# A change to a kernel

A Trainium2 kernel in Tile. Each change is traced through the code before it is run; then its result is given, and at the end why.

## The inputs

From the reference program:

~~~python
D_MODEL = 2048
BATCH = 1
SEQ = 512
DEPTH = 1
MIX_WIDTH = D_MODEL
ATTN_WIDTH = MIX_WIDTH // 2
DELTA_WIDTH = MIX_WIDTH - ATTN_WIDTH
ATTN_HEAD_DIM = 64
N_ATTN_HEADS = ATTN_WIDTH // ATTN_HEAD_DIM
N_KV_HEADS = N_ATTN_HEADS // 4
GQA_GROUP = N_ATTN_HEADS // N_KV_HEADS
WINDOW = 128
ATTN_BLOCK = 128
NEG_INF = -1e30
N_BUCKETS = 32
MAX_DISTANCE = 128
DELTA_HEAD_DIM = 128
N_DELTA_HEADS = DELTA_WIDTH // DELTA_HEAD_DIM
CONV_WIDTH = 4
CHUNK = 64
D_FF = 4 * D_MODEL
DN_ALPHA = (2.0 * DEPTH) ** 0.25
DN_BETA = (8.0 * DEPTH) ** -0.25
LN_EPS = 1e-5
RMS_EPS = 1e-6
COL_ATTN_Q = N_ATTN_HEADS * ATTN_HEAD_DIM
COL_ATTN_KV = N_KV_HEADS * ATTN_HEAD_DIM
COL_DELTA_QKV = 3 * DELTA_WIDTH
COL_DELTA_SCALAR = N_DELTA_HEADS
COL_DELTA_Z = DELTA_WIDTH
N_IN_COLS = COL_ATTN_Q + 2 * COL_ATTN_KV + COL_DELTA_QKV + 2 * COL_DELTA_SCALAR + COL_DELTA_Z
kernel_name = "hymba_swa_sink_gdn_deepnorm"
_drawn_inputs = setup_inputs
def setup_inputs(seed: int = 0) -> dict:
    key = jax.random.key(seed)
    ks = jax.random.split(key, 16)
    f32 = jnp.float32
    x = jax.random.normal(ks[0], (BATCH, SEQ, D_MODEL), f32)
    w_in = jax.random.normal(ks[1], (DEPTH, D_MODEL, N_IN_COLS), f32) * D_MODEL ** -0.5
    conv_w = jax.random.normal(ks[2], (DEPTH, CONV_WIDTH, 1, COL_DELTA_QKV), f32) * CONV_WIDTH ** -0.5
    a_log = jnp.log(jax.random.uniform(ks[3], (DEPTH, N_DELTA_HEADS), f32, 1.0, 16.0))
    dt = jnp.exp(jax.random.uniform(ks[4], (DEPTH, N_DELTA_HEADS), f32, math.log(1e-3), math.log(1e-1)))
    dt_bias = dt + jnp.log(-jnp.expm1(-dt))
    delta_norm_w = 1.0 + 0.02 * jax.random.normal(ks[5], (DEPTH, DELTA_HEAD_DIM), f32)
    attn_sinks = 0.5 * jax.random.normal(ks[6], (DEPTH, N_ATTN_HEADS), f32)
    rel_bias = 0.5 * jax.random.normal(ks[7], (N_BUCKETS, N_ATTN_HEADS), f32)
    w_o = jax.random.normal(ks[8], (DEPTH, MIX_WIDTH, D_MODEL), f32) * (MIX_WIDTH ** -0.5 * DN_BETA)
    ln1_g = 1.0 + 0.02 * jax.random.normal(ks[9], (DEPTH, D_MODEL), f32)
    ln1_b = 0.02 * jax.random.normal(ks[10], (DEPTH, D_MODEL), f32)
    w_up = jax.random.normal(ks[11], (DEPTH, D_MODEL, D_FF), f32) * D_MODEL ** -0.5
    w_down = jax.random.normal(ks[12], (DEPTH, D_FF, D_MODEL), f32) * (D_FF ** -0.5 * DN_BETA)
    ln2_g = 1.0 + 0.02 * jax.random.normal(ks[13], (DEPTH, D_MODEL), f32)
    ln2_b = 0.02 * jax.random.normal(ks[14], (DEPTH, D_MODEL), f32)
    return {"x": x, "w_in": w_in, "conv_w": conv_w, "a_log": a_log, "dt_bias": dt_bias,
            "delta_norm_w": delta_norm_w, "attn_sinks": attn_sinks, "rel_bias": rel_bias,
            "w_o": w_o, "ln1_g": ln1_g, "ln1_b": ln1_b, "w_up": w_up, "w_down": w_down,
            "ln2_g": ln2_g, "ln2_b": ln2_b}
def setup_inputs(seed=0):
    import zlib
    import numpy as np
    out = dict(_drawn_inputs(seed))
    spreads = {}
    factors = {'delta_norm_w': 8.0,
     'attn_sinks': 32.018,
     'ln1_g': 2.673,
     'ln1_b': 2.728,
     'ln2_g': 7.702,
     'ln2_b': 7.738,
     'rel_bias': 4.371}
    for name, (base, spread) in spreads.items():
        noise = np.random.default_rng([zlib.crc32(name.encode()), seed]).standard_normal(out[name].shape)
        drawn = base * np.exp(spread * noise) if base else spread * noise
        out[name] = __import__('jax').numpy.asarray(drawn.astype(out[name].dtype))
    for name, factor in factors.items():
        out[name] = (out[name] * factor).astype(out[name].dtype)
    return out
~~~

## The kernel

This version passes the check below. Parts that the changes do not touch are left out, as marked.

~~~python
import math
from collections import deque
from contextlib import ExitStack
import concourse.bass as bass
import concourse.tile as tile
from concourse import mybir
from concourse._compat import with_exitstack
F32 = mybir.dt.float32
F32R = mybir.dt.float32r
I32 = mybir.dt.int32
AF = mybir.ActivationFunctionType
ALU = mybir.AluOpType
PSUM = bass.MemoryType.PSUM
DRAM = bass.MemoryType.DRAM
P = 128
S = 512
D = 2048
KT = D // P
TT = S // P
NH = 16
HD = 64
NKV = 4
NDH = 8
FF = 8192
ALPHA = 2.0 ** 0.25
RMS_EPS = 1e-6
LN_EPS = 1e-5
QCOL = 0
KCOL = 1024
VCOL = 1280
DQCOL = 1536
DKCOL = 2560
DVCOL = 3584
ABCOL = 4608
ZCOL = 4624
LEVS = (4, 5)
BS = 16
REP = 384
NREP = 32
FIRST = (0, 3, 4, 2, 1, 5, 6)
ORDER = (0, 3, 4, 6, 2, 1, 5)
PAIR = {0: ("a", (0, 0, 1)), 3: ("e", (0, 0, 1)), 4: ("f", (1, 1, 1)), 6: ("f", (0, 1, 1)),
        2: ("a", (0, 1, -1)), 1: ("a", (1, 1, -1)), 5: ("a", (1, 0, 1))}
LONE = {0: ("a", (0, 0, 1)), 1: ("d", (1, 1, -1)), 2: ("a", (1, 0, 1), (1, 1, -1), (0, 1, -1)),
        3: ("e", (0, 0, 1)), 4: ("f", (1, 1, 1)), 5: ("d", (1, 0, 1)), 6: ("f", (0, 1, 1))}
FINISH = ("AAAA", "AAAA", "AAAA", "ABDD")
@with_exitstack
def hymba_layer(ctx: ExitStack, tc: tile.TileContext, i, out, dbg=None):
    nc = tc.nc
    x, w_in, w_o, w_up, w_down = i["x"], i["w_in"], i["w_o"], i["w_up"], i["w_down"]
    const = ctx.enter_context(tc.tile_pool(name="const", bufs=1))
    small = ctx.enter_context(tc.tile_pool(name="small", bufs=2))
    mm = ctx.enter_context(tc.tile_pool(name="mm", bufs=4, space=PSUM))
    aux = ctx.enter_context(tc.tile_pool(name="aux", bufs=4, space=PSUM))
    dram = ctx.enter_context(tc.tile_pool(name="dram", bufs=1, space=DRAM))
    actp = ctx.enter_context(tc.tile_pool(name="actp", bufs=8))
    fp = None
    def slot(pool):
        return pool.tile([P, 2048], F32R, tag="F" if pool is fp else "slot", name="slot")
    def halves(t):
        return t.rearrange("p (a k s) -> p a k s", a=2, k=2)
    def op_view(t):
        return t.rearrange("p (a k s) -> p a k s", a=2, k=4)
    def act_tiles():
        hs, ls = [], []
        for _ in range(8):
            v = halves(slot(actp))
            hs += [v[:, 0, 0, :], v[:, 0, 1, :]]
            ls += [v[:, 1, 0, :], v[:, 1, 1, :]]
        return hs, ls
    xH, xL = act_tiles()
    resp = ctx.enter_context(tc.tile_pool(name="resp", bufs=1, side="right"))
    mix = resp.tile([P, KT, S], F32, name="mix")
    y = mix.rearrange("p k s -> p (k s)").rearrange("p (t d) -> p t d", t=TT)
    wp = ctx.enter_context(tc.tile_pool(name="wp", bufs=2, side="right"))
    def bank(name):
        return aux.tile([P, 512], F32, tag="aux", name=name)
    def mmbank(name):
        return mm.tile([P, 512], F32, tag="mm", name=name)
    def v3(ap):
        return ap.rearrange("p (t c) -> p t c", t=TT)
    def mul3(ps, wh, wl, xh, xl, start, stop, more=False):
        for a, b, first, last in ((wh, xh, start, False), (wh, xl, False, False), (wl, xh, False, stop)):
            nc.tensor.matmul(ps, a, b, start=first, stop=last, skip_group_check=more)
    def split(hi, lo, src):
        nc.scalar.activation(hi, src, AF.Copy)
        nc.vector.tensor_tensor(out=lo, in0=src, in1=hi.bitcast(F32), op=ALU.subtract)
    class Stream:
        def __init__(self, pool, raws, cuts):
            kinds = ("raw", "T", "W")
            self.loads, self.free, self.live = ({k: deque() for k in kinds} for _ in range(3))
            self.ops, self.ready = deque(), deque()
            self.raws, self.last, self.n_cut, self.n_op = {}, {}, 0, 0
            self.cut_free, self.used, self.kept = deque(), [], None
            self.base = pool.tile([P, raws, 1024], F32, name="raws", bufs=1)
            self.free["raw"].extend(self.base[:, j, :] for j in range(raws))
            self.n_raw = raws
            self.room(pool.tile([P, cuts, 2048], F32R, name="cuts", bufs=1))
        def room(self, t):
            self.cut_free.extend(t[:, j, :] for j in range(t.shape[1]))
        def block(self, *srcs, tag="raw", gate=0):
            key = len(self.last)
            self.last[key] = None
            self.loads[tag].append((key, srcs, gate))
            return key
        def add(self, keys, make=None, dst=None, then=None):
            for k in keys:
                self.last[k] = self.n_op
            self.ops.append((keys, make, dst, then))
            self.n_op += 1
        def load(self, tag):
            live, loads, free = self.live[tag], self.loads[tag], self.free[tag]
            while live and self.last[live[0][0]] < self.n_cut:
                free.append(live.popleft()[1])
            if not loads or loads[0][2] > self.n_cut:
                return False
            other = self.loads[{"raw": "W", "W": "raw"}.get(tag, tag)]
            ahead = bool(other) and other[0][0] < loads[0][0]
            if tag == "raw" and ahead:
                return False
            if not free:
                raw, pairs = self.free["raw"], self.free["W"]
                if tag == "W" and not ahead and len(raw) == self.n_raw:
                    raw.clear()
                    free.extend(self.base[:, j:j + 2, :] for j in range(0, self.n_raw, 2))
                elif tag == "raw":
                    pair = next((t for t in pairs if t is not self.kept), None)
                    if pair is not None:
                        self.free["W"] = deque(t for t in pairs if t is not pair)
                        free.extend(pair[:, j, :] for j in range(2))
            if not free:
                return False
            key, srcs, _ = loads.popleft()
            tok = free.popleft()
            if tag == "W":
                raw = tok
                nc.sync.dma_start(raw, srcs[0])
            else:
                a = srcs[0].shape[1]
                raw = tok.rearrange("p (a b) -> p a b", a=a)
                n = 1024 // a // len(srcs)
                for j, src in enumerate(srcs):
                    nc.sync.dma_start(raw[:, :, j * n:(j + 1) * n], src)
            self.raws[key] = raw
            live.append((key, tok))
            return True
        def cut(self):
            if not self.ops:
                return False
            keys, make, dst, then = self.ops[0]
            if any(k not in self.raws for k in keys) or (dst is None and not self.cut_free):
                return False
            self.ops.popleft()
            src = [self.raws[k] for k in keys]
            src = make(*src) if make else src[0]
            tok = None
            if callable(dst):
                dst = dst()
            if dst is None:
                tok = self.cut_free.popleft()
                if len(src.shape) == 4:
                    v = tok.rearrange("p (h k n c) -> p h k n c", h=2, k=2, n=2)
                    split(v[:, 0], v[:, 1], src)
                    v = tok.rearrange("p (h k c) -> p h k c", h=2, k=2)
                else:
                    v = tok.rearrange("p (h a b) -> p h a b", h=2, a=src.shape[1])
                    split(v[:, 0], v[:, 1], src)
                dst = v[:, 0], v[:, 1]
            else:
                split(*dst, src)
            if then:
                what, nxt_ = then
                to = src
                if len(src.shape) == 4:
                    to, nxt_, kh = self.raws[keys[0]], *nxt_
                    to = to[:, :, kh * 512:(kh + 1) * 512]
                    nxt_ = nxt_[:, :, kh * 512:(kh + 1) * 512]
                if what == "add":
                    nc.gpsimd.dma_start(to, nxt_, accum_op=ALU.add)
                else:
                    nc.sync.dma_start(to, nxt_)
            self.ready.append((*dst, tok))
            self.n_cut += 1
            return True
        def pump(self):
            while self.load("raw") or self.load("T") or self.load("W") or self.cut():
                pass
        def get(self, n=1):
            self.cut_free.extend(t for t in self.used if t is not None)
            self.used = []
            out = []
            for _ in range(n):
                self.pump()
                hi, lo, tok = self.ready.popleft()
                self.used.append(tok)
                out.append((hi, lo))
            self.pump()
            return out if n > 1 else out[0]
    def rows_cols(src, r0, c0, n_rows, n_cols):
        return src[r0:r0 + n_rows, c0:c0 + n_cols].rearrange("(k p) c -> p k c", p=P)
    ws = Stream(wp, 4, 2)
    def rsqrt(yy, xx, n):
        iv = small.tile([P, n], I32, tag=f"rs_i{n}", name="rs_i")
        nc.vector.tensor_scalar(out=iv, in0=xx.bitcast(I32), scalar1=1, scalar2=None,
                                op0=ALU.logical_shift_right)
        nc.vector.tensor_scalar(out=iv, in0=iv, scalar1=-1, scalar2=0x5F3759DF,
                                op0=ALU.mult, op1=ALU.add)
        t = small.tile([P, n], F32, tag=f"rs_t{n}", name="rs_t")
        cur = iv.bitcast(F32)
        for _ in range(3):
            nc.vector.scalar_tensor_tensor(out=t, in0=cur, scalar=-0.5, in1=cur,
                                           op0=ALU.mult, op1=ALU.mult)
            nc.vector.tensor_tensor(out=t, in0=t, in1=xx, op=ALU.mult)
            nc.vector.scalar_tensor_tensor(out=yy, in0=t, scalar=1.5, in1=cur,
                                           op0=ALU.add, op1=ALU.mult)
            cur = yy
    fronts, chains = deque(), deque()
    def tick():
        for q in (fronts, chains):
            while q:
                try:
                    next(q[0])
                    break
                except StopIteration:
                    q.popleft()
    eye = const.tile([P, P], F32, name="eye")
    nc.sync.dma_start(eye, i["eye"])
    ident = eye
    pca = ExitStack()
    consta = pca.enter_context(tc.tile_pool(name="consta", bufs=1))
    xld = ExitStack()
    xlp = xld.enter_context(tc.tile_pool(name="xlp", bufs=4))
    xr = x.rearrange("(t p) d -> p t d", p=P)
    xcs = {}
    def load_x(c):
        xc = xlp.tile([P, TT, 256], F32, tag="xc", name="xc")
        nc.sync.dma_start(xc, xr[:, :, c * 256:(c + 1) * 256])
        xcs[c] = xc
    def x_tile(kt):
        xc = xcs[kt // 2]
        k0 = (kt % 2) * P
        ps = bank("ps_xt")
        for t in range(TT):
            nc.tensor.transpose(ps[:, t * P:(t + 1) * P], xc[:, t, k0:k0 + P], ident)
        split(xH[kt], xL[kt], ps)
# ... lines 246 to 252 left out
    def proj(before=None, ticks=1):
        pss = [mmbank(f"pj{f}") for f in range(2)]
        for u in range(4):
            for k in range(4):
                kt = u * 4 + k
                if before is not None:
                    before(kt)
                if k == 0:
                    hi, lo = ws.get()
                for f in range(2):
                    fs = slice(f * P, (f + 1) * P)
                    mul3(pss[f], hi[:, k, fs], lo[:, k, fs], xH[kt], xL[kt],
                         kt == 0, kt == KT - 1)
                for _ in range(ticks):
                    tick()
        return pss
    load_x(0)
    ws.load("raw")
    load_x(1)
    load_x(2)
    rep = dram.tile([NH, (NREP + 1) * REP], F32, name="rep")
    rel = xlp.tile([33, NH], F32, tag="rel", name="rel", bufs=1)
    hot = xlp.tile([33, REP], F32, tag="hot", name="hot", bufs=1)
    def load_bias():
        nc.sync.dma_start(rel[0:32, :], i["rel"])
        nc.sync.dma_start(hot, i["hot"])
        nc.vector.tensor_scalar(out=rel[0:32, :], in0=rel[0:32, :], scalar1=-1.0, scalar2=None,
                                op0=ALU.mult)
        nc.vector.memset(rel[32:33, :], 1e30)
    def make_bias():
        ps = bank("ps_vec")
        nc.tensor.matmul(ps[0:NH, 0:REP], rel, hot, start=True, stop=True)
        vec = xlp.tile([NH, REP], F32, tag="vec", name="vec", bufs=1)
        nc.vector.tensor_copy(vec, ps[0:NH, 0:REP])
        nc.gpsimd.dma_start(rep.rearrange("h (r m) -> h r m", m=REP)[:, 0:NREP, :],
                            vec.unsqueeze(1).broadcast_to([NH, NREP, REP]))
    def load_bias_of(dst, h):
        for q0 in range(0, P, NREP):
            o = P - 1 - q0
            src = rep[h, o:o + NREP * (REP - 1)].rearrange("(q m) -> q m", m=REP - 1)
            nc.gpsimd.dma_start(dst[q0:q0 + NREP, :], src[:, 0:256])
    def first_x(kt):
        if kt == 0:
            for k in range(3):
                x_tile(k)
        if kt % 2 == 0 and kt // 2 + 3 < 8:
            load_x(kt // 2 + 3)
        if kt + 3 < KT:
            x_tile(kt + 3)
        if kt == 8:
            load_bias()
        if kt == 12:
            make_bias()
# ... lines 306 to 308 left out
    cvp = cv.enter_context(tc.tile_pool(name="cvp", bufs=2))
    pat = ExitStack()
    at = pat.enter_context(tc.tile_pool(name="at", bufs=2))
    kd = at.tile([P, NKV, S], F32, name="kd", bufs=1)
    vt = at.tile([P, TT, 2, P], F32, name="vt", bufs=1)
    for f in range(2):
        nc.scalar.activation(kd[0:64, 2 * f, :], kps[f][0:64, :], AF.Copy)
        nc.scalar.activation(kd[64:128, 2 * f + 1, :], kps[f][64:128, :], AF.Copy)
        nc.gpsimd.dma_start(kd[64:128, 2 * f, :], kd[0:64, 2 * f, :])
        nc.gpsimd.dma_start(kd[0:64, 2 * f + 1, :], kd[64:128, 2 * f + 1, :])
    cst = consta.tile([P, 6, P], F32, name="cst")
    nc.sync.dma_start(cst, i["cst"])
    triu, negm = cst[:, 0, :], cst[:, 1, :]
    lev = {l: cst[:, 2 + n, :] for n, l in enumerate(LEVS)}
    eyes = cst[0:64, 4:6, :].rearrange("p a b -> p (a b)").rearrange("p (i c) -> p i c", i=BS)
    ones = consta.tile([P, P], F32, name="ones")
    nc.vector.memset(ones, 1.0)
    convw = consta.tile([P, 24, 4], F32, name="convw")
    nc.sync.dma_start(convw, i["conv"])
    lnT = const.tile([P, 2, KT], F32, name="lnT")
    nc.sync.dma_start(lnT, i["ln1T"])
    dnw = consta.tile([P, 1], F32, name="dnw")
    nc.sync.dma_start(dnw, i["dnw"])
    nc.vector.tensor_scalar(out=dnw, in0=dnw, scalar1=0.5, scalar2=None, op0=ALU.mult)
    rows = consta.tile([P, 3, 16], F32, name="rows")
    nc.sync.dma_start(rows, i["rows"].partition_broadcast(P))
    sink, dtb, alog = rows[:, 0, :], rows[:, 1, 0:8], rows[:, 2, 0:8]
    nsink = consta.tile([P, NH], F32, name="nsink")
    nc.vector.tensor_scalar(out=nsink, in0=sink, scalar1=-1.0, scalar2=None, op0=ALU.mult)
    negA = consta.tile([P, 8], F32, name="negA")
    nc.scalar.activation(negA, alog, AF.Exp)
    nc.vector.tensor_scalar(out=negA, in0=negA, scalar1=-1.0, scalar2=None, op0=ALU.mult)
    beta = consta.tile([P, TT, 8], F32, name="beta")
    G_c = consta.tile([P, TT, 8], F32, name="G_c")
    eG = consta.tile([P, TT, 8], F32, name="eG")
    eL = consta.tile([P, TT, 8], F32, name="eL")
    eD = consta.tile([P, TT, 8], F32, name="eD")
    grow = dram.tile([TT * 8, P], F32, name="grow")
    def ab_front():
        wab = at.tile([P, KT, 16], F32, tag="pT", name="wab")
        nc.sync.dma_start(wab, w_in[:, ABCOL:ABCOL + 16].rearrange("(k p) c -> p k c", p=P))
        whl = at.tile([P, KT, 2, 16], F32R, tag="pT", name="whl")
        split(whl[:, :, 0, :], whl[:, :, 1, :], wab)
# ... lines 352 to 357 left out
        abT = at.tile([32, S], F32, tag="vf", name="abT")
# ... lines 359 to 363 left out
        ab = at.tile([P, TT, 16], F32, name="ab", bufs=1)
# ... lines 365 to 370 left out
        def stile(name):
            return at.tile([P, TT, 8], F32, tag="s_" + name, name=name, bufs=1)
# ... lines 373 to 375 left out
        ey = stile("ey")
        nc.vector.scalar_tensor_tensor(out=ey, in0=xa, scalar=-1.0, in1=xa, op0=ALU.mult, op1=ALU.min)
        nc.scalar.activation(ey, ey, AF.Exp)
        yield
# ... lines 380 to 397 left out
        gflat = g_c.rearrange("p t h -> p (t h)")
        nc.tensor.matmul(psG[:, 0:32], triu, gflat, start=True, stop=True)
        nc.tensor.matmul(psG[:, 32:64], ones, gflat, start=True, stop=True)
        gfl = G_c.rearrange("p t h -> p (t h)")
        nc.vector.tensor_copy(gfl, psG[:, 0:32])
# ... lines 403 to 410 left out
        gT = at.tile([32, P], F32, name="gT", bufs=1)
        nc.vector.tensor_copy(gT, psr[0:32, 0:P])
        nc.gpsimd.dma_start(grow, gT)
        yield
    fronts.append(ab_front())
    vps = proj()
    def v_front(vps):
        vfs = []
        for f in range(2):
            vf = at.tile([P, S], F32, tag="vf", name="vf")
# ... lines 421 to 430 left out
    def attend(f, ps_q):
        e = f // 2
        vf_, vh = e // 2, (e % 2) * 64
        qT = at.tile([P, S], F32, tag="qT", name="qT")
        nc.scalar.activation(qT, ps_q, AF.Copy, scale=-0.125)
        nmax, ssum, esk, lg, pT, bias = ([None] * 2 for _ in range(6))
        for a in range(2):
            h = 2 * f + a
            bias[a] = at.tile([P, 256], F32, tag="bias", name="bias")
            load_bias_of(bias[a], h)
            nmax[a] = small.tile([P, TT], F32, tag="nmax", name="nmax")
            ssum[a] = small.tile([P, TT], F32, tag="ssum", name="ssum")
            esk[a] = small.tile([P, TT], F32, tag="esk", name="esk")
            lg[a] = at.tile([P, TT, 256], F32, tag="lg", name="lg")
            pT[a] = at.tile([P, TT, 2, P], F32, tag="pT", name="pT")
# ... lines 446 to 515 left out
    ch = pd.enter_context(tc.tile_pool(name="ch", bufs=2))
    H2 = range(2)
    tri = dram.tile([2, P, TT * P], F32, name="tri")
    inv = dram.tile([2, P, TT * P], F32, name="inv")
    def diagonal(m, a, t):
        v = m[a, 0, t * P:t * P + 1]
        return bass.AP(v.tensor, v.offset, [[BS * TT * P + BS, P // BS], [TT * P, BS], [1, BS]])
    def t2(tag, name, bufs=None):
        return ch.tile([P, TT, P], F32, tag=tag, name=name, bufs=bufs)
    def conv_silu2(ps, wi, tag, bufs):
        acc = cvp.tile([P, S], F32, tag="acc", name="acc")
        nc.scalar.activation(acc, ps, AF.Copy, scale=convw[:, wi, 3:4])
        for j in (1, 2, 3):
            nc.vector.scalar_tensor_tensor(
                out=acc[:, j:], in0=ps[:, :S - j], scalar=convw[:, wi, 3 - j:4 - j],
                in1=acc[:, j:], op0=ALU.mult, op1=ALU.add)
        th = cvp.tile([P, S], F32, tag="th", name="th")
        nc.scalar.activation(th, acc, AF.Tanh, scale=0.5)
        s2 = cvp.tile([P, S], F32, tag=tag, name="s2", bufs=bufs)
        nc.vector.scalar_tensor_tensor(out=s2, in0=th, scalar=1.0, in1=acc, op0=ALU.add, op1=ALU.mult)
        return s2
    def transposed(src, name):
        ps = bank(name)
        for t in range(TT):
            nc.tensor.transpose(ps[:, t * P:(t + 1) * P], src[:, t * P:(t + 1) * P], ident)
        return ps
    def sumsq(acc, src):
        for t in range(TT):
            jk = ch.tile([P, P], F32, tag="jk", name="jk")
            nc.scalar.activation(jk, src[:, t, :], AF.Square, accum_out=acc[:, t:t + 1])
    def col(t, a, c):
        return c[:, t, a:a + 1]
    def front(role, st, pss, pr):
# ... lines 549 to 568 left out
        if role == 1:
            ssk = st["ss"][:, 1, :, :].rearrange("p a t -> p (a t)")
            nc.vector.tensor_scalar(out=ssk, in0=ssk, scalar1=4 * RMS_EPS, scalar2=None, op0=ALU.add)
            rk = small.tile([P, 2, TT], F32, tag="rk", name="rk")
            rkf = rk.rearrange("p a t -> p (a t)")
            rsqrt(rkf, ssk, 8)
            ink = small.tile([P, 2, TT], F32, tag="ink", name="ink")
# ... lines 576 to 579 left out
            c1 = small.tile([P, TT, 2], F32, tag="c1", name="c1")
            c2 = small.tile([P, TT, 2], F32, tag="c2", name="c2")
            n1 = small.tile([P, TT, 2], F32, tag="n1", name="n1")
            n2 = small.tile([P, TT, 2], F32, tag="n2", name="n2")
# ... lines 584 to 591 left out
    def delta(pr, st):
        heads = [2 * pr, 2 * pr + 1]
        qT, kT, _ = st["s2"]
# ... lines 595 to 629 left out
        def masked(a, l):
            bl = t2("bl", "bl", 2)
            nc.gpsimd.tensor_tensor(out=bl, in0=B[a], in1=lev[l].unsqueeze(1).broadcast_to([P, TT, P]),
                                    op=ALU.mult)
            return bl
# ... lines 635 to 638 left out
        Nb = ch.tile([2 * TT * nb_, BS, BS], F32, tag="Nb", name="Nb", bufs=1)
        X = ch.tile([2 * TT * nb_, BS, BS], F32, tag="X", name="X", bufs=1)
# ... lines 641 to 648 left out
        for j in range(BS - 1):
            n, k = BS - 1 - j, j + 1
            d = ch.tile([2 * TT * nb_, n, k], F32, tag="dX", name="dX", bufs=1)
# ... lines 652 to 672 left out
        for l in LEVS:
            s = 1 << l
            nb = P // (2 * s)
            Z = [None] * 2
            for a in H2:
# ... lines 678 to 682 left out
                Z[a] = ch.tile([P, TT, 64], F32, tag="Z", name="Z")
# ... lines 684 to 700 left out
        Z = [None] * 2
        for a in H2:
# ... lines 703 to 710 left out
            Z[a] = ch.tile([P, TT, 64], F32, tag="Z", name="Z")
# ... lines 712 to 721 left out
        so = small.tile([P, 2, TT], F32, tag="so", name="so")
        o_sb = [t2("B", "o_sb") for _ in H2]
        St = [ch.tile([P, P], F32, tag="St", name="St") for _ in H2]
        for t in range(TT):
            tok = slice(t * P, (t + 1) * P)
            pss, R = [None] * 2, [None] * 2
            for a in H2:
# ... lines 729 to 734 left out
                R[a] = ch.tile([P, P], F32, tag="R", name="R")
# ... lines 736 to 741 left out
            for a in H2:
                nc.tensor.matmul(pss[a][:, 256:384], DT[a][:, t, :], R[a], start=True, stop=True)
                v1[a] = ch.tile([P, P], F32, tag="v1", name="v1")
                nc.scalar.activation(v1[a], pss[a][:, 256:384], AF.Copy, scale=col(t, a, n1 if t else c1))
                if t < TT - 1:
                    v2[a] = ch.tile([P, P], F32, tag="v2", name="v2")
# ... lines 748 to 774 left out
        ro = small.tile([P, 2, TT], F32, tag="ro", name="ro")
# ... lines 776 to 790 left out
    for pr in range(4):
        st = {"s2": [None] * 3, "K": [None] * 2, "V": [None] * 2,
              "ss": small.tile([P, 2, 2, TT], F32, tag="ss", name="ss")}
# ... lines 794 to 801 left out
        def temp():
            t = temps[-1]
            return [t[:, j].rearrange("p (k c) -> p k c", k=4) for j in range(2)]
        def plus(name, p, q, out=None):
            if out is None:
                out = temp()[("t1", "t2").index(name)]
            eng = nc.gpsimd if name in pool else nc.vector
            eng.tensor_tensor(out=out, in0=p, in1=q, op=ALU.add)
            t_[name] = out
            return out
        def make_t3(w22, w12, w11):
            plus("t1", w12, w11)
            return plus("t3", w22, w12, out=w12)
        def block(i_, j):
            return ws.block(blk(i_, j))
        def t2(w):
            return plus("t2", w, t_["t1"])
        def t4(w):
            return plus("t4", w, t_["t2"], out=t_["t2"])
# ... lines 821 to 839 left out
    CHAIN = {0: ("add", (0, 1)), 4: ("add", (1, 1)), 2: ("add", (1, 0)), 3: ("load", (1, 1)), 6: ("add", (0, 1))}
    def chained_pair(blks, gate=0):
        keys = [(ws.block(b(0, 0)), ws.block(b(1, 0), tag="T", gate=gate)) for b in blks]
        for m in ORDER:
            for (kx, ky), b in zip(keys, blks):
                then = CHAIN.get(m)
                ws.add([ky if m in (3, 6, 1) else kx], then=then and (then[0], b(*then[1])))
    def chained_wide(g, j):
        v = w_down.rearrange("r (c b) p e -> r b p c e", b=2)
        def both(i_, n):
            return v[2 * g + i_, n, :, j:j + 2, :]
        kx, ky = ws.block(both(0, 0), tag="W"), ws.block(both(1, 0), tag="W")
        for m in ORDER:
            for kh in range(2):
                then = CHAIN.get(m)
                ws.add([ky if m in (3, 6, 1) else kx],
                       lambda t, kh=kh: t.rearrange("p n (k c) -> p k n c", k=4)[:, 2 * kh:2 * kh + 2],
                       then=then and (then[0], (both(*then[1]), kh)))
    def up_block(kk, c):
        return lambda i_, j: w_up[kk + 2 * i_, 2 * c + j].rearrange("p (k c) -> p k c", k=4)
    def down_block(g, j):
        return lambda i_, n: w_down[2 * g + i_, 2 * j + n].rearrange("p (k c) -> p k c", k=4)
# ... lines 862 to 864 left out
    for pr in range(4):
# ... lines 866 to 869 left out
        for a in H2:
            kt = 8 + 2 * pr + a
            th = cvp.tile([P, S], F32, tag="th", name="th")
            nc.scalar.activation(th, zps[a], AF.Tanh, scale=0.5)
            zs = cvp.tile([P, S], F32, tag="acc", name="zs")
# ... lines 875 to 881 left out
    tq = ctx.enter_context(tc.tile_pool(name="tq", bufs=1))
    tqt = tq.tile([P, 2, 1024], F32, tag="T", name="tqt")
    temps.append(tqt)
    ws.free["T"].extend(tqt[:, j, :] for j in range(2))
    fp = ctx.enter_context(tc.tile_pool(name="fp", bufs=1))
    sb1 = ctx.enter_context(tc.tile_pool(name="sb1", bufs=2))
    sb2s = ExitStack()
    sb2 = sb2s.enter_context(tc.tile_pool(name="sb2", bufs=4))
    xts = ExitStack()
    xt = xts.enter_context(tc.tile_pool(name="xt", bufs=2, side="right"))
# ... lines 892 to 894 left out
    st1 = const.tile([P, TT, 4, 6], F32, name="st1")
    mv1 = const.tile([P, TT, 2], F32, name="mv1")
    rs1 = const.tile([P, TT], F32, name="rs1")
    epst = const.tile([P, 1], F32, name="epst")
    nc.vector.memset(epst, LN_EPS)
    def norm_stats(st, mv, rs, t):
        nc.vector.bn_aggr(out=mv[:, t, :], in_=st[:, t, :, :].rearrange("p n s -> p (n s)"))
        ve = small.tile([P, 1], F32, tag="ve", name="ve")
        sd = small.tile([P, 1], F32, tag="sd", name="sd")
        tn = small.tile([P, 1], F32, tag="tn", name="tn")
        r = rs[:, t:t + 1]
        nc.scalar.activation(sd, mv[:, t, 1:2], AF.Sqrt, bias=epst)
        nc.vector.tensor_scalar(out=ve, in0=mv[:, t, 1:2], scalar1=LN_EPS, scalar2=-0.5,
                                op0=ALU.add, op1=ALU.mult)
        nc.vector.reciprocal(out=sd, in_=sd)
        nc.vector.scalar_tensor_tensor(out=tn, in0=sd, scalar=ve, in1=sd, op0=ALU.mult, op1=ALU.mult)
        nc.vector.scalar_tensor_tensor(out=r, in0=tn, scalar=1.5, in1=sd, op0=ALU.add, op1=ALU.mult)
    def sub(eng, dst, p, q, op=ALU.subtract):
        eng.tensor_tensor(out=dst, in0=p, in1=q, op=op)
    xs = [[None] * 7, [None] * 7]
    a1s = {}
    def x1_half(s_, half, banks):
        kk, h = divmod(s_, 2)
        if half == 0:
            if h == 0:
                a1s[kk] = fp.tile([P, 2, 2, 2, 256], F32, tag="F", name="a1")
            dst = a1s[kk][:, h]
        else:
            dst = xt.tile([P, 2, 2, 256], F32, tag="a2", name="a2")
        for kh in range(2):
# ... lines 925 to 940 left out
    def x1_cuts(s_, ops):
        kk, h = divmod(s_, 2)
        for m, src in ops:
            nc.scalar.activation(xs[kk][m][:, 0, 2 * h:2 * h + 2, :], src, AF.Copy)
        for m, src in ops:
            hi, lo = [xs[kk][m][:, a_, 2 * h:2 * h + 2, :] for a_ in range(2)]
            nc.vector.tensor_tensor(out=lo, in0=src, in1=hi.bitcast(F32), op=ALU.subtract)
    def x1_a1(s_, banks):
        d = x1_half(s_, 0, banks)
        x1_cuts(s_, [(0, d[:, 0]), (3, d[:, 1])])
    def x1_a2(s_, banks):
# ... lines 952 to 954 left out
        s1 = fp.tile([P, 2, 256], F32, tag="U", name="s1", bufs=2)
        s2 = fp.tile([P, 2, 256], F32, tag="U", name="s2", bufs=2)
        eng = nc.gpsimd if kk else nc.vector
        sub(eng, s1, a21, a22)
        sub(eng, s2, s1, a11)
# ... lines 960 to 963 left out
    def x1_first():
        for m in (0, 3):
            xs[0][m] = op_view(slot(sb1))
        for s_ in range(2):
            x1_a1(s_, lambda: bank("ps_x1"))
    mH, mL = act_tiles()
    for kt in range(KT):
        split(mH[kt], mL[kt], mix[:, kt, :])
    nc.sync.dma_start(y, x.rearrange("(t p) d -> p t d", p=P))
    for n in range(4):
        ns = slice(n * 512, (n + 1) * 512)
        pss = [mmbank(f"po{t}") for t in range(TT)]
        def part(t, kt, hi, lo):
            tok = slice(t * P, (t + 1) * P)
            mul3(pss[t], mH[kt][:, tok], mL[kt][:, tok], hi, lo, kt == 0, kt == KT - 1)
        def evac(t):
            nc.vector.scalar_tensor_tensor(out=y[:, t, ns], in0=y[:, t, ns], scalar=ALPHA,
                                           in1=pss[t], op0=ALU.mult, op1=ALU.add)
            nc.vector.bn_stats(out=st1[:, t, n, :], in_=y[:, t, ns])
        for u in range(8 if n < 3 else 4):
            hi, lo = ws.get()
            for t in range(TT):
                for k in range(2):
                    part(t, u * 2 + k, hi[:, k, :], lo[:, k, :])
        if n < 3:
            for t in range(TT):
                evac(t)
            if n == 0:
                sq0 = small.tile([P, 1], F32, tag="sd", name="sq0")
                nc.scalar.activation(sq0, st1[:, 0, 0, 2:3], AF.Sqrt)
            continue
        for u in range(4):
            ws.get()
        for t in range(TT):
            for k in range(8):
# ... lines 999 to 1003 left out
            if t < TT - 1:
                nmr = small.tile([P, 1], F32, tag="nmr", name="nmr")
# ... lines 1006 to 1014 left out
    NCH = FF // 512
    ND = FF // 1024
    st2 = const.tile([P, TT, 4, 6], F32, name="st2")
    mv2 = const.tile([P, TT, 2], F32, name="mv2")
    rs2 = const.tile([P, TT], F32, name="rs2")
    hd = dram.tile([NCH, P, 4 * S], F32, name="hd")
    n_bank = [0]
    def nb():
        n_bank[0] += 1
        return mmbank("b") if n_bank[0] % 2 else bank("b")
# ... lines 1025 to 1030 left out
    for g in range(ND):
        for j in (0, 2):
            if g < ND - 1 or j == 0:
                chained_wide(g, j)
            else:
                summed_set(down_block(g, j))
    def residual():
        for n in range(4):
            ns = slice(n * 512, (n + 1) * 512)
            gb = []
            for k in range(2):
                g = fp.tile([P, S], F32, tag="U", name="g", bufs=2)
                nc.sync.dma_start(g, i["ln"][k:k + 1, ns].partition_broadcast(P))
                gb.append(g)
            for _ in range(7):
                yield
            for g in gb:
                tc.keep_in_program_order(nc.scalar.activation(g, g, AF.Copy, scale=ALPHA))
            yield
            for t in range(TT):
                for g, op in zip(gb, (ALU.mult, ALU.add)):
                    tc.keep_in_program_order(
                        nc.vector.tensor_tensor(out=y[:, t, ns], in0=y[:, t, ns], in1=g, op=op))
                    yield
    def up(c, banks, before=None):
        for kk in range(2):
            for n, m in enumerate(FIRST if c == 0 and kk == 0 else range(7)):
                if before is not None:
                    before(kk, n)
                hi, lo = ws.get()
                op = xs[kk][m]
                for f in range(2):
                    for k in range(4):
                        fs = slice(f * P, (f + 1) * P)
                        first, last = kk == 0 and f == 0 and k == 0, kk == 1 and f == 1 and k == 3
                        mul3(banks(m)[:, f * 256:(f + 1) * 256], hi[:, k, fs], lo[:, k, fs],
                             op[:, 0, k, :], op[:, 1, k, :], first, last)
                if kk == 1:
                    up_evac(c, m, banks)
    def bank_set():
        got = {}
        def b(m):
            if m not in got:
                got[m] = nb()
            return got[m]
        return b
    hold = {}
    def quarter(row, col):
        if not hold:
            hold["F"] = fp.tile([P, 4, S], F32, tag="F", name="F")
        return (slice(None), slice(2 * col, 2 * col + 2), slice(row * 256, (row + 1) * 256))
    def up_done(c, row, col):
        q = quarter(row, col)
        v = hold["F"][q]
        nc.scalar.activation(v, v, AF.Relu)
        nc.scalar.activation(v, v, AF.Square)
        nc.sync.dma_start(hd[c].rearrange("p (f s) -> p f s", f=4)[q], v)
    def up_evac(c, m, banks):
        def b(k):
            return banks(k).rearrange("p (f s) -> p f s", f=2)
        f11, f21, f12, f22 = (hold["F"][quarter(*q)] if hold or quarter(0, 0) else None
                              for q in ((0, 0), (1, 0), (0, 1), (1, 1)))
        if m == 0:
            hold["U"] = fp.tile([P, 2, 256], F32, tag="U", name="U", bufs=2)
        U = hold["U"]
        if m == 0:
            nc.scalar.activation(f11, b(0), AF.Copy)
        elif m == 2:
            sub(nc.vector, U, f11, b(2), ALU.add)
            sub(nc.vector, f21, U, b(1), ALU.add)
        elif m == 3:
            sub(nc.vector, f11, f11, b(3), ALU.add)
            up_done(c, 0, 0)
        elif m == 4:
            sub(nc.vector, U, b(4), U)
            sub(nc.vector, f22, U, b(1))
            up_done(c, 1, 1)
        elif m == 5:
            sub(nc.vector, f21, f21, b(5), ALU.add)
            up_done(c, 1, 0)
        elif m == 6:
            sub(nc.vector, f12, U, b(6), ALU.add)
            up_done(c, 0, 1)
    def up_pair(c, before):
        banks = [{}, {}]
        for m in ORDER:
            key, (row, col, sign) = PAIR[m]
            for kk in range(2):
                hi, lo = ws.get()
                before()
                first = key not in banks[kk]
                if first:
                    banks[kk][key] = nb()
                ps, op = banks[kk][key], xs[kk][m]
                for f in range(2):
                    for k in range(4):
                        fs = slice(f * P, (f + 1) * P)
                        mul3(ps[:, f * 256:(f + 1) * 256], hi[:, k, fs], lo[:, k, fs],
                             op[:, 0, k, :], op[:, 1, k, :], first and f == 0 and k == 0,
                             f == 1 and k == 3, more=not first)
                v, b = hold["F"][quarter(row, col)], ps.rearrange("p (f s) -> p f s", f=2)
                if kk == 0 and m in (0, 4, 6, 5):
                    nc.scalar.activation(v, b, AF.Copy)
                else:
                    sub(nc.vector, v, v, b, ALU.add if sign > 0 else ALU.subtract)
                if kk == 1 and m in (3, 2, 1, 5):
                    up_done(c, row, col)
# ... lines 1138 to 1142 left out
    banks0 = [nb() for _ in range(8)]
    todo = deque([lambda s_=s_, f=f: f(s_, lambda: banks0[7]) for f in (x1_a1, x1_a2) for s_ in (2, 3)])
    def first_up(kk, n):
        if kk == 0 and n == 2:
            order = deque(banks0[m] for m in (1, 5, 6, 7))
            for s_ in range(2):
                x1_a2(s_, order.popleft)
        elif kk == 0 and n > 2 and todo:
            todo.popleft()()
    fp2s = {}
    free, sums = deque(), []
    def free_slot():
        tok = free.popleft()
        return tok, slot(tok) if tok in (sb1, actp) else tok
    def quads(f0, f1):
        return f0[:, :, 0:256], f0[:, :, 256:512], f1[:, :, 0:256], f1[:, :, 256:512]
    class Rows:
        def __init__(self, g):
            self.f = []
            for k in range(2):
                f = fp2s["p"].tile([P, 4, S], F32, tag="F", name="hf", bufs=2)
                nc.sync.dma_start(f.rearrange("p f s -> p (f s)"), hd[2 * g + k])
                self.f.append(f)
            self.ops, self.toks, self.g = {}, {}, g
        def cut(self, m, src):
            tok, v = free_slot()
            v = op_view(v)
            split(v[:, 0], v[:, 1], src)
            self.ops[m] = v
            self.toks[m] = tok
        def sum(self, n, p, q, op=ALU.subtract):
            out = sums[0][:, n]
            sub(nc.vector, out, p, q, op)
            return out
        def make(self):
            a11, a21, a12, a22 = quads(*self.f)
            m = ORDER[len(self.ops)]
            if m == 0:
                self.s1 = self.sum(0, a21, a22)
                self.cut(0, a11)
            elif m == 3:
                self.s2 = self.sum(1, self.s1, a11)
                self.cut(3, a12)
            elif m == 4:
                self.cut(4, self.s1)
                self.s1 = self.sum(0, self.s2, a12, ALU.add)
            elif m == 6:
                self.cut(6, self.s1)
                self.s1 = self.sum(0, a11, a21)
            else:
                self.cut(m, {2: self.s2, 1: self.s1, 5: a22}[m])
    nxt = []
    def last_up(kk, n):
        if kk == 1 and n == 0:
            sb2s.close()
            p = fp2s["p"] = ctx.enter_context(tc.tile_pool(name="fp2", bufs=1))
            ws.room(p.tile([P, 1, 2048], F32R, name="cut4"))
            ws.free["W"].append(p.tile([P, 2, 1024], F32, name="pair"))
            sums.append(slot(sb1).bitcast(F32).rearrange("p (a k s) -> p a k s", a=2, k=4))
            free.extend([sb1] + [actp] * 8)
            nxt.append(Rows(0))
        elif kk == 1 and n >= 1:
            nxt[0].make()
    rest = residual()
    for c in range(NCH):
        if c == 0:
            up(c, lambda m: banks0[m], first_up)
            xts.close()
            tq2 = ctx.enter_context(tc.tile_pool(name="tq2", bufs=1, side="right"))
            ws.room(tq2.tile([P, 1, 2048], F32R, name="cut3"))
        elif c == NCH - 1:
            up(c, bank_set(), last_up)
        else:
            up_pair(c, lambda: next(rest, None) if c >= 2 else None)
    def down(j, w, order, table, rows, after):
        banks = {}
        yj = y[:, :, j * 512:(j + w) * 512].rearrange("p t (n c) -> p t n c", n=w)
        for m in order:
            key, *outs = table[m]
            first = key not in banks
            if first:
                banks[key] = [nb() for _ in range(w)]
            op = rows.ops[m]
            for kh in range(w):
                hi, lo = ws.get()
                for t in range(2):
                    tok = slice(t * P, (t + 1) * P)
                    ps, o = (banks[key][t], 0) if w == 2 else (banks[key][0], t * 256)
                    for k in range(4 // w):
                        kk = kh * 2 + k
                        mul3(ps[:, o:o + w * 256], op[:, 0, kk, tok], op[:, 1, kk, tok], hi[:, k, :], lo[:, k, :],
                             first and kk == 0 and o == 0, kk == 3 and (w == 2 or t == 1), more=not first)
                    if w == 2 and kh:
                        for row, col, sign in outs:
                            v = yj[:, 2 * row + t, :, col * 256:(col + 1) * 256]
                            sub(nc.vector, v, v, ps.rearrange("p (n c) -> p n c", n=2),
                                ALU.add if sign > 0 else ALU.subtract)
            if w == 1:
                for row, col, sign in outs:
                    v = yj[:, 2 * row:2 * row + 2, 0, col * 256:(col + 1) * 256]
                    sub(nc.vector, v, v, ps.rearrange("p (t c) -> p t c", t=2),
                        ALU.add if sign > 0 else ALU.subtract)
            after(m)
    rows = nxt[0]
    while len(rows.ops) < 7:
        rows.make()
    F2 = hold["F"].rearrange("p f s -> p (f s)")
    ws.kept = F2.rearrange("p (n c) -> p n c", n=2)
    ws.free["W"].append(ws.kept)
    temps.append(ws.kept)
    free.append(tq.tile([P, 2048], F32R, tag="T", name="slot"))
    steps = {(0, 4), (0, 2), (0, 5), (2, 0), (2, 3), (2, 4), (2, 6)}
    for g in range(ND - 1):
        new = Rows(g + 1)
        def after(m):
            if j == 2:
                free.append(rows.toks[m])
            if (j, m) in steps:
                new.make()
        for j in (0, 2):
            down(j, 2, ORDER, PAIR, rows, after)
        rows = new
    rows.cut(7, rows.f[0][:, :, 256:512])
    resident = []
    def res_slot():
        if free:
            t = free_slot()[1]
        else:
            t = fp2s["p"].tile([P, 2048], F32R, tag="F", name="wres", bufs=2)
        v = t.rearrange("p (a k c) -> p a k c", a=2, k=2)
        resident.append(v)
        return v[:, 0], v[:, 1]
    for u in range(4):
        k0 = (u % 2) * 2
        ws.add([ws.block(*(w_down[2 * ND - 2 + u // 2, 6 + n].rearrange("p (k c) -> p k c", k=4)[:, k0:k0 + 2, :]
                           for n in range(2)))], dst=res_slot)
    for j0, w, order, table in ((0, 2, ORDER, PAIR), (2, 1, range(7), LONE)):
        down(j0, w, order, table, rows, lambda m: None)
        for j in range(j0, j0 + w):
            for t in range(TT):
# ... lines 1283 to 1285 left out
    for n in range(4):
        nc.sync.dma_start(g2[n], i["ln"][2:4, n * 512:(n + 1) * 512].partition_broadcast(P))
    ov = out.rearrange("b (t p) d -> (b p) t d", p=P)
    def finish(t):
        nmr = small.tile([P, 1], F32, tag="nmr", name="nmr")
        nc.vector.scalar_tensor_tensor(out=nmr, in0=mv2[:, t, 0:1], scalar=-1.0,
                                       in1=rs2[:, t:t + 1], op0=ALU.mult, op1=ALU.mult)
        for n in range(4):
# ... lines 1294 to 1301 left out
            else:
                nc.scalar.activation(yt, yt, AF.Identity, scale=rs2[:, t:t + 1], bias=nmr)
                nc.vector.tensor_tensor(out=yt, in0=yt, in1=g, op=ALU.mult)
                (nc.gpsimd if way == "A" else nc.vector).tensor_tensor(out=yt, in0=yt, in1=b, op=ALU.add)
            nc.sync.dma_start(ov[:, t, ns], yt)
    for _ in range(4):
        ws.get()
    for t in range(TT):
        o = (t % 2) * P
        ps = nb()
        for k in range(8):
            v = rows.ops[((0, 3), (7, 5))[t // 2][k // 4]]
            w = resident[k // 2]
            mul3(ps, v[:, 0, k % 4, o:o + P], v[:, 1, k % 4, o:o + P], w[:, 0, k % 2, :], w[:, 1, k % 2, :],
# ... lines 1316 to 1321 left out
def _shape_constants():
# ... lines 1323 to 1329 left out
    e = np.tile(np.eye(BS).reshape(1, 2, P), (P, 1, 1))
# ... lines 1331 to 1333 left out
    for m in range(REP):
        n = 255 - m
        if 0 <= n < 128:
            b = n
            if n >= 16:
                b = 16 + int(np.float32(np.log(np.float32(n) / np.float32(16))) / np.float32(math.log(8.0))
                             * np.float32(16))
                b = min(b, 31)
            hot[b, m] = 1.0
        else:
            hot[32, m] = 1.0
    return cst, hot
def _blocks(w):
    r, c = w.shape
    return w.reshape(r // 512, 4, P, c // 256, 256).transpose(0, 3, 2, 1, 4).reshape(r // 512, c // 256, P, 1024)
def _arrays(a):
    import numpy as np
    cst, hot = _shape_constants()
    rows = np.zeros((3, 16), np.float32)
    rows[0] = a["attn_sinks"][0]
    rows[1, :8] = a["dt_bias"][0]
    rows[2, :8] = a["a_log"][0]
    d = {
        "x": a["x"][0], "w_in": a["w_in"][0], "w_o": a["w_o"][0],
# ... lines 1358 to 1360 left out
        "dnw": a["delta_norm_w"][0].reshape(P, 1),
        "rows": rows, "rel": a["rel_bias"], "hot": hot, "cst": cst, "eye": np.eye(P, dtype=np.float32),
        "ln": np.stack([a["ln1_g"][0], a["ln1_b"][0], a["ln2_g"][0], a["ln2_b"][0]]),
    }
    return {k: np.ascontiguousarray(v) for k, v in d.items()}
def kernel(**inputs):
# ... lines 1367 to 1372 left out
    for k, v in arrays.items():
        feed[f"in_{k}_dram"] = v
        aps[k] = nc.dram_tensor(f"in_{k}_dram", v.shape, mybir.dt.from_np(v.dtype), kind="ExternalInput").ap()
    out = nc.dram_tensor("out_0_dram", (1, S, D), F32, kind="ExternalOutput").ap()
# ... lines 1377 to 1381 left out
~~~

## The check

Each version is built for the chip and then run in the instruction-level simulator with its race detector on. The run must end, and the outputs must be finite and agree with the reference within bounds. A version can fail by a data race, a semaphore race, a deadlock, NaN or inf, wrong values, a read of memory that it has not written, or a refusal by the build. The simulator fills memory that was never written with NaN and refuses most reads of bytes that still belong to an earlier tile. Tile gives a tile its slot at its first write; tiles of one tag take their slots in the order in which the code first writes them, while other ready work may be reordered; a deadlock over slots is found when the kernel is built. The race detector takes semaphore waits and drains, with what follows from them, as order. Queue order serves between TensorE's matmuls and transposes, except in the row-tile case below; on another engine it does not order a compute instruction's write after an earlier compute instruction's read, whatever the distance. It also counts as data races, when nothing orders them, two engines on one PSUM bank and 32-partition quadrant, reads included; two matmuls from different row tiles of one tiling mode into one bank and quadrant; and two Pool instructions in which different Q7 cores both read or both write the same 16 partitions, the cores being counted from each operand's start partition. A wait on an engine's compute instruction covers its earlier compute instructions. Most reads of SBUF or PSUM bytes last written under another tensor's name are refused, padding included.

## Change 1, to the kernel above

~~~diff
--- before.py
+++ after.py
@@ -177,6 +177,8 @@
                     nxt_ = nxt_[:, :, kh * 512:(kh + 1) * 512]
                 if what == "add":
                     nc.gpsimd.dma_start(to, nxt_, accum_op=ALU.add)
+                elif len(src.shape) == 4:
+                    nc.gpsimd.dma_start(to, nxt_)
                 else:
                     nc.sync.dma_start(to, nxt_)
             self.ready.append((*dst, tok))
@@ -185,16 +187,18 @@
         def pump(self):
             while self.load("raw") or self.load("T") or self.load("W") or self.cut():
                 pass
-        def get(self, n=1):
+        def get(self, n=1, pump=True):
             self.cut_free.extend(t for t in self.used if t is not None)
             self.used = []
             out = []
             for _ in range(n):
-                self.pump()
+                if pump or not self.ready:
+                    self.pump()
                 hi, lo, tok = self.ready.popleft()
                 self.used.append(tok)
                 out.append((hi, lo))
-            self.pump()
+            if pump:
+                self.pump()
             return out if n > 1 else out[0]
     def rows_cols(src, r0, c0, n_rows, n_cols):
         return src[r0:r0 + n_rows, c0:c0 + n_cols].rearrange("(k p) c -> p k c", p=P)
@@ -1159,11 +1163,16 @@
     class Rows:
         def __init__(self, g):
             self.f = []
+            self.pieces = deque()
             for k in range(2):
                 f = fp2s["p"].tile([P, 4, S], F32, tag="F", name="hf", bufs=2)
-                nc.sync.dma_start(f.rearrange("p f s -> p (f s)"), hd[2 * g + k])
                 self.f.append(f)
+                self.pieces.extend((f, k, a) for a in range(4))
             self.ops, self.toks, self.g = {}, {}, g
+        def load(self, n):
+            for _ in range(min(n, len(self.pieces))):
+                f, k, a = self.pieces.popleft()
+                nc.sync.dma_start(f[:, a, :], hd[2 * self.g + k][:, a * S:(a + 1) * S])
         def cut(self, m, src):
             tok, v = free_slot()
             v = op_view(v)
@@ -1201,6 +1210,7 @@
             sums.append(slot(sb1).bitcast(F32).rearrange("p (a k s) -> p a k s", a=2, k=4))
             free.extend([sb1] + [actp] * 8)
             nxt.append(Rows(0))
+            nxt[0].load(8)
         elif kk == 1 and n >= 1:
             nxt[0].make()
     rest = residual()
@@ -1214,7 +1224,7 @@
             up(c, bank_set(), last_up)
         else:
             up_pair(c, lambda: next(rest, None) if c >= 2 else None)
-    def down(j, w, order, table, rows, after):
+    def down(j, w, order, table, rows, after, beside=None):
         banks = {}
         yj = y[:, :, j * 512:(j + w) * 512].rearrange("p t (n c) -> p t n c", n=w)
         for m in order:
@@ -1224,7 +1234,9 @@
                 banks[key] = [nb() for _ in range(w)]
             op = rows.ops[m]
             for kh in range(w):
-                hi, lo = ws.get()
+                hi, lo = ws.get(pump=kh == 0)
+                if beside:
+                    beside(m, kh)
                 for t in range(2):
                     tok = slice(t * P, (t + 1) * P)
                     ps, o = (banks[key][t], 0) if w == 2 else (banks[key][0], t * 256)
@@ -1237,6 +1249,8 @@
                             v = yj[:, 2 * row + t, :, col * 256:(col + 1) * 256]
                             sub(nc.vector, v, v, ps.rearrange("p (n c) -> p n c", n=2),
                                 ALU.add if sign > 0 else ALU.subtract)
+                if kh:
+                    ws.pump()
             if w == 1:
                 for row, col, sign in outs:
                     v = yj[:, 2 * row:2 * row + 2, 0, col * 256:(col + 1) * 256]
@@ -1251,16 +1265,21 @@
     ws.free["W"].append(ws.kept)
     temps.append(ws.kept)
     free.append(tq.tile([P, 2048], F32R, tag="T", name="slot"))
-    steps = {(0, 4), (0, 2), (0, 5), (2, 0), (2, 3), (2, 4), (2, 6)}
+    steps = {(0, 6): 1, (0, 5): 1, (2, 0): 1, (2, 3): 1, (2, 6): 1, (2, 5): 2}
+    steps0 = {(0, 5): 1, (2, 0): 1, (2, 3): 1, (2, 6): 2, (2, 5): 2}
     for g in range(ND - 1):
         new = Rows(g + 1)
+        def beside(m, kh):
+            if g or j or ORDER.index(m) >= 2:
+                new.load(1)
+            if kh == 0:
+                for _ in range((steps if g else steps0).get((j, m), 0)):
+                    new.make()
         def after(m):
             if j == 2:
                 free.append(rows.toks[m])
-            if (j, m) in steps:
-                new.make()
         for j in (0, 2):
-            down(j, 2, ORDER, PAIR, rows, after)
+            down(j, 2, ORDER, PAIR, rows, after, beside)
         rows = new
     rows.cut(7, rows.f[0][:, :, 256:512])
     resident = []
~~~

### Trace

1. The diff, hunk by hunk.
 - `cut`: when `src` has four dimensions (the `chained_wide` ops), the chained "load" moves from `nc.sync` to `nc.gpsimd`. It touches the raw pair slices.
 - `Stream.get`: gains `pump=True`. With False it pumps only if `ready` is empty, and not afterwards.
 - `Rows.__init__`: the two whole-tile loads of `hd[2 * g + k]` become eight queued pieces `(f, k, a)`. A new `load(n)` issues them, one `[P, 512]` slice each.
 - `last_up`: `nxt[0].load(8)` is added.
 - `down`: new `beside`; `ws.get(pump=kh == 0)`; `ws.pump()` after the second half.
 - Main loop: `steps` becomes a dict, `steps0` serves g = 0, and `new.make()` moves from `after` to `beside`. Touched are tag "F" of `fp2s["p"]`, the `free` tokens and the `sums` tile.

2. The queue change in `cut`. `nc.gpsimd.dma_start(to, nxt_)` copies F32 `w_down` into an F32 raw half, so there is no cast and no transpose. The destination is SBUF and the source DRAM, which a DMA issued from GpSimd may access. The neighbours on that queue are the accumulating DMAs to the same pairs. The Trainium skill warns that two DMAs through one engine are not ordered, so only a completion wait counts. Both go through Tile tiles, and Tile records the write-after-read against the `split` of the old bytes and the write-after-write against the earlier add. No fault here.

3. `get(pump=False)`. Can `ready.popleft()` meet an empty queue? At kh = 0 the get pumps before and after. At kh = 1, `if pump or not self.ready: self.pump()` pumps if nothing is ready, after kh = 0's token has gone back to `cut_free`. The same cut would then be possible as before. At the end of kh = 1, `ws.pump()` cuts into the slot that kh = 0's matmuls read, and those matmuls are already issued, so the write follows its readers in program order. With w = 1, kh is only 0 and the pump is the ordinary one; `if kh:` is false. This holds.

4. `Rows(0)`. `nxt.append(Rows(0))` then `nxt[0].load(8)` issues all eight pieces: f0 a = 0..3, then f1 a = 0..3. `hd[2 * self.g + k][:, a * S:(a + 1) * S]` is the a-th 512 columns of `[P, 2048]`, matching `f[:, a, :]`. The first `make` comes at kk = 1, n = 1, later in the code. Same bytes as the removed load.

5. Counts of `make`. `steps` gives 1+1+1+1+1+2 = 7; `steps0` gives 1+1+1+2+2 = 7. Each `Rows` reaches seven ops before `rows = new`.

6. Tokens. `free` begins with 9 tokens; `Rows(0)` takes 7, and the tq slot brings it to 3 at the loop's start.
 - g = 0: (0,5) leaves 2. j = 2: m = 0 takes one (1), `after` returns one (2). m = 3: 1, 2. m = 4 returns one: 3. m = 6 takes two: 1, then 2. m = 2: 3. m = 1: 4. m = 5 takes two: 2, then 3.
 - g = 1: (0,6) leaves 2, (0,5) leaves 1. j = 2: m = 0: 0, 1. m = 3: 0, 1. m = 4: 2. m = 6: 1, 2. m = 2: 3. m = 1: 4. m = 5: 2, 3.
 
 It never goes below zero, so `popleft` does not fail. A returned token's operand has already had its matmuls issued, since `after` follows them.

7. Are all the pieces loaded before the first `make`? What `make` needs first: `m = ORDER[0] = 0`, so `self.s1 = self.sum(0, a21, a22)`. By `quads`, a21 is `f0[:, :, 256:512]` and a22 is `f1[:, :, 256:512]`. The middle index runs over all four, so all eight pieces except their first column halves are read, `f1[:, 3, 256:512]` among them.

 g = 0: `ORDER.index(m) >= 2` begins at m = 4. m = 4 loads pieces 1, 2; m = 6 loads 3, 4; m = 2 loads 5, 6; m = 1 loads 7, 8. The first make is at (0,5), after all eight. Correct.

 g = 1: the guard `if g or j or ...` is true on every call. Each call loads one piece, and `beside` is called for kh = 0 and kh = 1.
 - m = 0: pieces 1, 2 (f0 a = 0, 1).
 - m = 3: pieces 3, 4 (f0 a = 2, 3).
 - m = 4: pieces 5, 6 (f1 a = 0, 1).
 - m = 6, kh = 0: piece 7 (f1 a = 2). In the same call `kh == 0` holds and `steps.get((0, 6), 0)` is 1, so `new.make()` runs.
 
 Piece 8, `f1[:, 3, :]`, is only loaded at m = 6, kh = 1, after the make in program order.

8. Is there any other writer of that slice? The removed line `nc.sync.dma_start(f.rearrange("p f s -> p (f s)"), hd[2 * g + k])` was the whole write. `Rows.__init__` now only appends to `pieces`. No other line calls `load` on `new`, and `new = Rows(g + 1)` is a fresh object with eight queued pieces. So the DVE subtract reads `f1[:, 3, 256:512]` of a tile whose fourth quarter nobody has written under its name.

 Tile cannot repair this: dependencies are tracked from accesses in program order, so the later DMA becomes a write after that read. The slot belongs to tag "F" with `bufs=2`; at g = 1 the new `hf` tiles take the slots of the previous `Rows`, whose last `make` was at g = 0, (2,5). The missing quarter therefore still holds the earlier `hf` tile's bytes, and that read is refused.

9. The remaining places. The `Rows` objects write `sums[0]` slots 0 and 1 in the order of their makes, and doubled makes keep the order. For g = 0 the tq slot is first taken at (2,3), the third make of that pass, later than before. `rows.cut(7, rows.f[0][:, :, 256:512])` reads the last `Rows`, whose pieces are all issued by then. The tag "F" `wres` tiles come after that.

10. Weighing. Steps 2 to 6 close. Step 7 is a miscount by one piece for every g from 1 to 6, certain on any schedule, because the write comes after the read in program order. No earlier fault precedes it at g = 0. Without the refusal, wrong values would follow, since row block 3 of a22 would be stale. The forecast is a refused read of bytes that still belong to the earlier tile, met at g = 1, j = 0, m = 6.

Verdict before the run: it reads memory that it has not written, or goes out of bounds (chance of passing: 3 in 100).

### Result

The version read memory that it had not written, or went out of bounds.

~~~text
RuntimeError: Attempt to read data for sbuf tensor hf_14148 (id: 756) accessed memory that's potentially conflicting with
  - hf_13657 (line 1168, id: 748)
~~~

## Trying a fix

Step 7 found this fault. `hf_14148` is the new second `hf` tile, whose slot still holds bytes of `hf_13657`, an earlier tile from line 1168. The key `(0, 6)` in `steps` starts `new.make()` with seven of the eight pieces loaded, so the fix is a later first make.

~~~diff
--- before.py
+++ after.py
@@ -1266,5 +1266,5 @@
     temps.append(ws.kept)
     free.append(tq.tile([P, 2048], F32R, tag="T", name="slot"))
-    steps = {(0, 6): 1, (0, 5): 1, (2, 0): 1, (2, 3): 1, (2, 6): 1, (2, 5): 2}
+    steps = {(0, 2): 1, (0, 5): 1, (2, 0): 1, (2, 3): 1, (2, 6): 1, (2, 5): 2}
     steps0 = {(0, 5): 1, (2, 0): 1, (2, 3): 1, (2, 6): 2, (2, 5): 2}
     for g in range(ND - 1):
~~~

Pieces 7 and 8 are issued in the two calls of m = 6, and m = 2 follows it in `ORDER`, so the first make reads two fully written tiles. The makes still number seven, and `free` still goes 3, 2, 1 before j = 2. For g = 0 nothing moves. The remaining risk is a fault that the refused read hid, in the new pumping order or the GpSimd loads; both read as ordered through Tile. Chance of passing: 88 in 100.

The patched version passed the check.

The pass confirms that moving the first make behind piece eight closes the refused read, in the simulator only, as the patched version was not run on a chip. The patch cures the fault: every piece is now written before its reader. It gives up one position of `ORDER` for the first make at g = 1 to 6; the pieces, the seven makes and the new pumping stay. Issuing the pieces sooner in `beside` would serve too.

## Why change 1 failed

The rule comes from the checker's terms: most reads of bytes that still belong to an earlier tile are refused. Tile orders conflicting accesses as the program writes them, so a DMA written after the read cannot supply it.

Before the change, the whole-tile load in `Rows.__init__` stood ahead of every `make` of its object and wrote both tiles in full.

By the code, a chip would be harmed: the subtract would use stale data (not run).

The trace in hindsight. The forecast was right. Step 7 decided it, and step 8 ruled out another writer. Recounting gives 7 makes for both dicts, a token count that never falls below zero, and g from 1 to 6 since ND is 8. The g and m of the first failing read are not printed in the result and rest on the count. One reason in step 2 is misplaced. `CHAIN` gives its "load" to m = 3, the first op in `ORDER` on `ky`, so no add to that block comes before it. The earlier write of those bytes is the block's first load from `nc.sync`, and the add at m = 6 comes after the chained load. Tile orders these too, so the step's conclusion stands. The patched version's pass supports the conclusions of steps 2 to 6, whose doubts lie in code it keeps, in the simulator only. No second fault showed.

To carry over. When one whole-tile load is split into pieces issued along a loop, count for each kind of trip (the first g and the later ones) the pieces issued before the first reader in program order, against the pieces that reader touches.
